# A change to a kernel

A Trainium2 kernel in raw Bass. Each change is traced through the code before it is run; then its result is given, and at the end why.

## The inputs

From the reference program:

~~~python
D_MODEL = 2048
BATCH = 1
SEQ = 256
DEPTH = 2
N_MIXERS = 2
N_RET_LAYERS = (DEPTH + 1) // 2
N_POOL_LAYERS = DEPTH // 2
EPS = 1e-6
N_RET_HEADS = 8
RET_QK_DIM = D_MODEL
RET_V_DIM = 2 * D_MODEL
RET_HEAD_QK = RET_QK_DIM // N_RET_HEADS
RET_HEAD_V = RET_V_DIM // N_RET_HEADS
RET_GATE_DIM = RET_V_DIM
RET_IN_COLS = 2 * RET_QK_DIM + RET_V_DIM + RET_GATE_DIM
RET_CHUNK = 128
ROPE_BASE = 10000.0
POOL_WIDTH = 2 * D_MODEL
POOL_WINDOWS = (2, 4, 8, 16)
POOL_GROUPS = len(POOL_WINDOWS)
POOL_GROUP_DIM = POOL_WIDTH // POOL_GROUPS
DEPTH_2 = 1
Q_BLOCK = 128
ROPE_THETA = 10000.0
NORM_EPS = 1e-6
MLA_HEADS = 8
MLA_NOPE_DIM = 128
MLA_ROPE_DIM = 64
MLA_V_DIM = 128
MLA_Q_LORA = 512
MLA_KV_LORA = 256
MLA_OUT = MLA_HEADS * MLA_V_DIM
DIFF_HEADS = 4
DIFF_HEAD_DIM = 128
DIFF_V_DIM = 2 * DIFF_HEAD_DIM
DIFF_W = DIFF_HEADS * 2 * DIFF_HEAD_DIM
DIFF_OUT = DIFF_HEADS * DIFF_V_DIM
MIX_WIDTH = MLA_OUT + DIFF_OUT
IN_WIDTH = sum(IN_SPLITS)
MEM_TOKENS = 256
X_HEADS = 4
def setup_inputs(seed=0):
    out = dict(first_inputs(seed))
    for name, value in second_inputs(seed + 1).items():
        if name != "x":
            out[name + "_2"] = value
    return out
def setup_inputs(seed=0):
    import zlib
    import numpy as np
    out = dict(_drawn_inputs(seed))
    spreads = {}
    factors = {'pool_b_grp': 5.028,
     'g_mix_2': 3.021,
     'g_q_lat_2': 8.0,
     'g_kv_lat_2': 8.0,
     'lambda_k1_2': 8.0,
     'g_diff_sub_2': 4.928,
     'g_xattn_2': 8.0,
     'g_mem_2': 8.0,
     'g_ffn_2': 4.295,
     'g_final_2': 2.738}
    for name, (base, spread) in spreads.items():
        noise = np.random.default_rng([zlib.crc32(name.encode()), seed]).standard_normal(out[name].shape)
        drawn = base * np.exp(spread * noise) if base else spread * noise
        out[name] = __import__('jax').numpy.asarray(drawn.astype(out[name].dtype))
    for name, factor in factors.items():
        out[name] = (out[name] * factor).astype(out[name].dtype)
    return out
~~~

## The kernel

This version passes the check below. Parts that the changes do not touch are left out, as marked.

~~~python
import math
from contextlib import ExitStack
import concourse.bass as bass
from concourse import mybir
import numpy as np
F32 = mybir.dt.float32
F32R = mybir.dt.float32r
I32 = mybir.dt.int32
ACT = mybir.ActivationFunctionType
ALU = mybir.AluOpType
AXX = mybir.AxisListType.X
P = 128
SEQ = 256
TT = SEQ // P
D = 2048
# ... lines 16 to 24 stand in the diff
RET_HEADS, RET_DK, RET_DV = 8, 256, 512
RET_PAIRS = RET_HEADS // 2
POOL_GROUPS, POOL_GW = 4, 1024
POOL_WINDOWS = (2, 4, 8, 16)
FFN = 5632
FC = FFN // NB
MLA_HEADS, MLA_NOPE, MLA_ROPE, MLA_V = 8, 128, 64, 128
Q_LORA, KV_LORA = 512, 256
DIFF_HEADS, DIFF_D, DIFF_V = 4, 128, 256
X_HEADS, X_D = 4, 128
LAMBDA_INIT = 0.8 - 0.6 * math.exp(-0.3 * 0)
COL_CKV, COL_DQ = Q_LORA, Q_LORA + KV_LORA + MLA_ROPE
CKV_N = KV_LORA + MLA_ROPE
G_RET, G_GN, G_POOL, G_PS, G_FN = 0, 16, 48, 64, 96
G_MIX, G_XA, G_MEM, G_FFN, G_QL, G_KVL, G_DF = 0, 16, 32, 48, 64, 68, 70
TWO_PI = 2.0 * math.pi
PI_A = 6.28125
PI_B = float(np.float32(round((TWO_PI - PI_A) * 2 ** 17) / 2 ** 17))
PI_C = float(np.float32(TWO_PI - PI_A - PI_B))
ROUND = 12582912.0
PI_SAFE = 3.1415925
class Pos:
    def __init__(self, at, i=None, step=0):
        self.at, self.i, self.step = at, i, step
    def __add__(self, n):
        return Pos(self.at + n, self.i, self.step)
    def __sub__(self, n):
        return Pos(self.at - n, self.i, self.step)
    def __mod__(self, m):
        assert self.step % m == 0
        return self.at % m
    def __floordiv__(self, m):
        assert self.step % m == 0
        return Pos(self.at // m, self.i, self.step // m)
    def value(self, times=1, plus=0):
        v = self.at * times + plus
        return v if self.i is None else self.i * (self.step * times) + v
class Steps:
    def __init__(self, eng, sem):
        self.eng, self.sem, self.pos = eng, sem, Pos(0)
    def mark(self, ins):
        ins.then_inc(self.sem, 1)
        self.pos = self.pos + 1
    def wait(self):
        self.eng.wait_ge(self.sem, self.pos.value())
    def enter(self, i, first, step):
        self.top, self.step = self.pos.at, step
        self.pos = Pos(self.top - first * step, i, step)
        self.start = self.pos.at
    def leave(self, turns):
        assert self.pos.at - self.start == self.step, (self.pos.at - self.start, self.step)
        self.pos = Pos(self.top + turns * self.step)
def build(nc, x, ret_w_in, ret_w_out, pool_w_in, pool_w_grp, pool_b_grp, pool_w_out, final_norm, mem, positions,
          w_in, w_uq, w_ukv, lambda_q1, lambda_k1, lambda_q2, lambda_k2, w_out, w_xq, w_xk, w_xv, w_xo,
          w_gate, w_up, w_down, g_final, x_turned, mem_turned, gains_a, gains_b,
          identity, ret_cos, ret_sin, decay, counts, inv_freq, out):
    with ExitStack() as ctx:
        def sb(name, shape, dt=F32):
            return ctx.enter_context(nc.sbuf_tensor(name, shape, dt))
        def sem(name):
            return ctx.enter_context(nc.semaphore(name))
        def stage(*tensors):
            with ExitStack() as st:
                made = [st.enter_context(nc.sbuf_tensor(t[0], t[1], t[2] if len(t) > 2 else F32)) for t in tensors]
            return made
        raw = sb("raw", [P, RAW, 2, 2, NB])
        hi = sb("hi", [P, HS, 2, NB], F32R)
        lo = sb("lo", [P, LS, 2, NB], F32R)
        X = sb("X", [P, TT, D])
# ... lines 94 to 100 stand in the diff
        al = sb("al", [P, 8, SEQ], F32R)
        mh, ml = stage(("mh", [P, 8, SEQ], F32R), ("ml", [P, 8, SEQ], F32R))
        lamb, invb, ang, turns, arg = stage(
            ("lamb", [P, 4, P]), ("invb", [P, 96]),
            ("ang", [P, TT, 96]), ("turns", [P, 2, TT, 96]), ("arg", [P, 2, TT, 96]))
        sb("mix_place", [P, 2 * 8 * SEQ])
        ident = sb("ident", [P, P])
        gain1 = sb("gain1", [P, P])
        gain2 = sb("gain2", [P, P])
        gain_in = sb("gain_in", [P, KT])
        gain_df = sb("gain_df", [P, 2])
        gain_cur = sb("gain_cur", [P, 8])
        cos2 = sb("cos2", [P, TT, 96])
        sin2 = sb("sin2", [P, TT, 96])
        stat = sb("stat", [P, 128])
        junk = sb("junk", [P, NB])
        krT = sb("krT", [P, 2, SEQ])
        qrp = sb("qrp", [P, 2, TT, P])
        krp = sb("krp", [P, TT, 3 * MLA_ROPE])
        SQ = stat[:, 0:8].rearrange("p (t c) -> p t c", t=TT)
        SS = stat[:, 8:10]
        MS = stat[:, 10:12]
        RS = stat[:, 12:14]
        RSK = stat[:, 14:16]
        R1 = stat[:, 16:18]
        R2 = stat[:, 18:20]
        RM = stat[:, 20:22]
        RQ = stat[:, 22:24]
        RKV = stat[:, 24:26]
        BN = stat[:, 26:38].rearrange("p (t s) -> p t s", t=TT)
        MV = stat[:, 38:46].rearrange("p (h t s) -> p h t s", h=2, t=TT)
        VR = stat[:, 46:50]
        GS = stat[:, 50:54]
        DS = stat[:, 54:62]
        DI = stat[:, 62:70]
        DR = stat[:, 70:78]
        MX = stat[:, 78:86].rearrange("p (n t) -> p n t", n=4)
        SUM = stat[:, 86:94].rearrange("p (n t) -> p n t", n=4)
        RP = stat[:, 94:102].rearrange("p (n t) -> p n t", n=4)
        RL = stat[:, 102:104]
        LSUM = stat[:, 104:106]
        LEXP = stat[:, 106:108]
        NLAM = stat[:, 108:109]
        POSF = stat[:, 110:112]
# ... lines 145 to 148 left out
        rqn, rkn, rtmp, rqT, rkT, rv, rz, rg, dec, rcs, qblk = stage(
# ... lines 150 to 162 left out
        un, pz, pg, bb, pblk, upad, wsum, wmix, cnt = stage(
# ... lines 164 to 167 left out
        dqT, dkT, wn, wtmp, dvn, dp, dpT, ckn, wblk = stage(
# ... lines 169 to 175 left out
        mp, qn, mtmp, kn, mpT = stage(
# ... lines 177 to 182 left out
        xqn, xqT, xkn, xkT, memn, xv, memT = stage(
# ... lines 184 to 193 left out
        sg, fg, gfb, fblk, fT = stage(("sg", [P, TT, NB]), ("fg", [P, TT, NB]), ("gfb", [P, D]),
                                      ("fblk", [P, TT, 4, 4 * BK]), ("fT", [P, TT * 4, 4 * BK]))
        across = [nc.dram_tensor(f"across{n}", (TT * P, 4, 4 * BK), F32).ap() for n in range(2)]
# ... lines 197 to 201 left out
        raw_landed = [sem(f"raw_landed{n}") for n in range(RAW)]
        hi_ready, lo_ready, half_used = sem("hi_ready"), sem("lo_ready"), sem("half_used")
# ... lines 204 to 218 left out
        dec_in, bb_in, cnt_in, fn_in, gf_in = sem("dec_in"), sem("bb_in"), sem("cnt_in"), sem("fn_in"), sem("gf_in")
# ... lines 220 to 261 left out
        FU, FJ, FG, FQ = OUT4_U + 4, OUT4_J + 4, OUT4_G + 2, OUT4_Q + 2
# ... lines 263 to 268 left out
        DOWN_U, DOWN_J = FU - 4 + 12 * FC, FJ - 4 + 6 * FC
# ... lines 270 to 292 left out
        def wait_job(eng, U_end):
            eng.wait_ge(half_used, U_end.value(2))
        def half_bank(c):
            return pair[(DOWN_J + c) % 2][c // 2]
        def wait_drained(eng, J):
            eng.wait_ge(drained[J % 2], (J // 2).value(plus=1))
        @block.sync
        def _(sp):
            def load(U, src, k=UK, n=NB):
                if not (U.i is None and U.at < RAW):
                    sp.wait_ge(lo_ready, U.value(2, -2 * RAW + 2))
                dst = raw[:, U % RAW].rearrange("p a b n -> p (a b) n")
                if n > NB:
                    dst = raw[:, U % RAW].rearrange("p a b n -> p a (b n)")
                sp.dma_start(dst[:, 0:k, 0:n], src).then_inc(raw_landed[U % RAW], 16)
# ... lines 308 to 334 left out
            def ret_turn(i):
                U, _, A = ret_at(i)
                first, h = i == 0, i
                for c in range(2):
# ... lines 339 to 351 left out
                    if c == 0 and not first:
                        sp.wait_ge(att_read, (A - 4).value())
# ... lines 354 to 369 left out
            def pool_turn(i):
                U, J, _, _ = pool_at(i)
                first, g = i == 0, i
                for c in range(2):
# ... lines 374 to 376 left out
                    if c == 0:
                        wait_drained(sp, J - (5 if i > 1 else 1))
                        if first:
                            sp.dma_start(cnt[:, :, :], counts.broadcast_to([P, POOL_GROUPS, PAD])).then_inc(cnt_in, 16)
# ... lines 381 to 419 left out
            def ffn_turn(i, n):
                U = ffn_at(None if n == 0 else i)[0]
                c = 0 if n == 0 else i
                if n == 0:
                    for u in range(4):
                        load(U + 2 * u, rows(w_gate[0], 512 * u, 0))
                        load(U + (2 * u + 1), rows(w_up[0], 512 * u, 0))
                        if u == 1:
                            sp.wait_ge(half_used, 2 * FU)
# ... lines 429 to 444 left out
            for j in range(4):
                load(Pos(DOWN_U + j), rows(w_down[0], (FC - 1) * NB, NB * j))
# ... lines 447 to 451 left out
                    if t == 1 and c in (1, 2):
                        sp.wait_ge(out_ready[1], c)
                    else:
                        sp.wait_ge(out_ready[0], (c + 1) if t == 0 else (5 if c == 0 else 6))
                    sp.dma_start(out_v[:, t, cols], X[:, t, cols]).then_inc(stored, 16)
            sp.wait_ge(stored, 16 * 4 * TT)
        @block.gpsimd
        def _(pool):
            def turn_across(n, blk, turned):
                pool.wait_ge(t_blocked, n + 1)
                if n >= 2:
                    pool.wait_ge(t_in, 64 * (n - 1))
                pool.dma_start(across[n % 2].rearrange("(t p) q c -> p t (q c)", p=P),
                               blk.rearrange("p t q c -> p t (q c)")).then_inc(t_out, 16)
                pool.wait_ge(t_out, 16 * (n + 1))
                for q in range(4):
                    pool.dma_start(turned[BK * q:BK * (q + 1), :, :],
                                   across[n % 2][:, q, :].rearrange("(b i) c -> i b c", i=BK)).then_inc(t_in, 16)
            def turn_stage(m, chunks=range(3)):
                for c in chunks:
                    turn_across(NX[m] + c, x_blk[m], xL[m][c])
            for i in range(RET_PAIRS):
                turn_across(ret_turned(i, 0), qblk[:, :, :, :], rqL)
                turn_across(ret_turned(i, 1), qblk[:, :, :, :], rkL)
                for hd in range(2):
                    turn_across(ret_turned(i, 2 + hd), rblk, rgT[hd])
            turn_stage(0)
            for i in range(POOL_GROUPS):
                for c in range(2):
                    turn_across(NP + 4 * i + c, pblk[:, :, :, :], unT[c])
                for c in range(2):
                    turn_across(NP + 4 * i + 2 + c, pblk[:, :, :, :], pgT[c])
            turn_stage(1)
            for j in range(4):
                turn_across(ND + j, wblk[:, :, :, :], dkL[j // 2] if j % 2 else dqL)
            turn_across(NQ, wblk[:, :, :, :], qL)
            turn_stage(2, range(4))
            turn_stage(3, range(1, 4))
            for i in range(FC):
                turn_across(NF + i, fblk[:, :, :, :], fT[:, :, :])
        @block.scalar
        def _(act):
            counted = Steps(act, squares)
            def sum_of_squares(src, n, to):
# ... lines 496 to 502 stand in the diff
                    act.wait_ge(raw_landed[U % RAW], (U // RAW).value(16, 16))
                for h in halves:
# ... lines 505 to 511 stand in the diff
                act.wait_ge(group_filled, G.value(plus=1))
                b = gbank[G % 2]
                if gain is None:
                    act.activation(dst[:, k:k + 2, :], b[:, :].rearrange("p (k s) -> p k s", k=2),
                                   ACT.Copy).then_inc(group_hi, 1)
                else:
                    act.activation(dst[:, k, :], b[:, 0:SEQ], ACT.Copy, scale=gain[:, col:col + 1])
                    act.activation(dst[:, k + 1, :], b[:, SEQ:2 * SEQ], ACT.Copy,
                                   scale=gain[:, col + 1:col + 2]).then_inc(group_hi, 1)
            def turned_high(n, turned, dst, k0):
                act.wait_ge(t_in, 64 * (n + 1))
                for k in range(4):
                    ins = act.activation(tokens_of(dst, k0 + k), rows_of(turned)[:, k], ACT.Copy,
                                         scale=gain_cur[:, k0 + k:k0 + k + 1])
                ins.then_inc(t_high, 1)
            def x_across(m, c, gain, col):
                act.wait_ge(t_in, 64 * (NX[m] + c + 1))
                for k in range(4):
                    ins = act.activation(tokens_of(xh, 4 * c + k), rows_of(xL[m][c])[:, k], ACT.Copy,
                                         scale=gain[:, col + 4 * c + k:col + 4 * c + k + 1])
                    if k % 2:
                        ins.then_inc(xt_high, 1)
                square(X, c)
            def copy_across(n, dst, turned, ready):
                act.wait_ge(t_in, 64 * (n + 1))
                act.activation(dst.rearrange("p k (b c) -> p k b c", c=BK), rows_of(turned), ACT.Copy).then_inc(ready, 1)
            def drain(J, U_end, dst, scale, func=ACT.Copy, n=NB):
                wait_job(act, U_end)
                for t in range(TT):
                    ins = act.activation(dst(t), pair[J % 2][t][:, 0:n], func, scale=scale[:, t:t + 1])
                ins.then_inc(drained[J % 2], 1)
            def square(src, c):
                for t in range(TT):
                    sum_of_squares(src[:, t, NB * c:NB * (c + 1)], NB, SQ[:, t, c:c + 1])
            def root(dst, src, n):
                act.wait_ge(inverse, n)
                act.activation(dst, src, ACT.Sqrt).then_inc(rms_ready, 1)
            def turn_two(G, c, gain, col):
                for k in range(2):
                    g = 2 * c + k
                    group_split(G + g, xh, 2 * g, gain, col + 2 * g)
                square(X, c)
            def turn_tail(U, G, gain, col, units, ahead, m=None):
# ... lines 555 to 572 left out
            for h in range(2):
                act.wait_ge(xT_in[4 - 4 * h], 16)
                given_high(xT, xh, 0, gain1, G_RET, x_high, range(2 * h, 2 * h + 2))
                split_hi(Pos(0), halves=(h,))
# ... lines 577 to 784 left out
            def drain_keys(j):
                J = Pos(MJ + 4 + j)
                act.wait_ge(half_used, 2 * (MU + 4) + j + 1)
# ... lines 788 to 814 left out
            split_hi(Pos(MU + 4), halves=(0,), across=True)
            drain_queries(3)
            split_hi(Pos(MU + 4), halves=(1,), across=True)
            drain_keys(0)
            split_hi(Pos(MU + 5), halves=(0,), across=True)
            split_hi(Pos(MU + 5), halves=(1,), across=True)
# ... lines 821 to 866 left out
            split_hi(Pos(OUT4_U + 1))
            for k in range(2):
                group_split(Pos(XLG + 4 + k), ah, 2 * k)
            for n in range(2, 12):
                split_hi(Pos(OUT4_U + n))
                if n == 3:
                    turn_two(Pos(OUT4_G), 0, gain2, G_FFN)
                if n in (6, 8, 10):
                    x_across(3, n // 2 - 2, gain2, G_FFN)
            root(RS, MS, 10)
            act.wait_ge(rms_ready, 10)
            def hidden_high(I, dst):
                act.wait_ge(t_in, (I + (NF - TF)).value(64))
                act.activation(dst[:, 0:4, :].rearrange("p k (b c) -> p k b c", c=BK),
                               rows_of(fT[:, :, :]), ACT.Copy).then_inc(t_high, 1)
            def ffn_turn(i, n):
                U, J, I, _ = ffn_at(None if n == 0 else i)
                if n == 0:
                    drain(J, U + 7, lambda t: sg[:, t, :], RS, ACT.Silu)
                    return
                for u in range(4):
                    split_hi(U + u)
                hidden_high(I, ah)
                U = U + 4
                for u in range(4):
                    split_hi(U + u)
                    if u == 1:
                        if n == 1:
                            wait_drained(act, J - 1)
                        drain(J, U, lambda t: sg[:, t, :], RS, ACT.Silu)
                U = U + 4
                if n:
                    for j in range(4):
                        split_hi(U + j)
            ffn_turn(0, 0)
            ffn_turn(1, 1)
            with act.Fori(2, FC) as i:
                ffn_turn(i, 2)
            def kept_hi(n):
                act.wait_ge(raw_landed[(DOWN_U + n) % RAW], 16 * ((DOWN_U + n) // RAW + 1))
                if n == 0:
                    act.wait_ge(half_used, 2 * (DOWN_U - 4))
                for h in range(2):
                    act.activation(hi_kept[:, 2 * n + h], raw[:, (DOWN_U + n) % RAW, h], ACT.Copy).then_inc(hi_ready, 1)
# ... lines 911 to 918 stand in the diff
                    act.wait_ge(half_summed, 4 * t + c + 1)
                    sum_of_squares(X[:, t, NB * c:NB * (c + 1)], NB, SQ[:, t, c:c + 1])
                act.wait_ge(inverse, 11 + t)
                act.activation(RS[:, t:t + 1], MS[:, t:t + 1], ACT.Sqrt).then_inc(rms_ready, 1)
            act.wait_ge(rms_ready, 12)
            act.wait_ge(x_renewed, 5)
            for c in (1, 2):
                xs = X[:, 1, NB * c:NB * (c + 1)]
                act.activation(xs, xs, ACT.Copy, scale=RS[:, 1:2]).then_inc(out_ready[1], 1)
        @block.vector
        def _(dve):
            steps = Steps(dve, dve_step)
# ... lines 931 to 941 stand in the diff
            def group_low(G, Q, dst, high, k, gain=None, col=0):
                dve.wait_ge(group_hi, Q.value(plus=1))
                b = gbank[G % 2]
                if gain is None:
                    dve.tensor_tensor(dst[:, k:k + 2, :], b[:, :].rearrange("p (k s) -> p k s", k=2),
                                      high[:, k:k + 2, :].bitcast(F32), ALU.subtract).then_inc(group_done, 1)
                else:
                    for n in range(2):
                        ins = dve.scalar_tensor_tensor(
                            dst[:, k + n, :], b[:, SEQ * n:SEQ * (n + 1)], gain[:, col + n:col + n + 1],
                            high[:, k + n, :].bitcast(F32), ALU.mult, ALU.subtract)
                    ins.then_inc(group_done, 1)
            def group_copy(G, dst):
                dve.wait_ge(group_filled, G.value(plus=1))
                dve.tensor_copy(dst, gbank[G % 2][:, :].rearrange("p (k s) -> p k s", k=2)).then_inc(group_done, 1)
            def turned_low(n, turned, dst, high, k0):
                dve.wait_ge(t_high, n + 1)
                for k in range(4):
                    ins = dve.scalar_tensor_tensor(tokens_of(dst, k0 + k), rows_of(turned)[:, k],
                                                   gain_cur[:, k0 + k:k0 + k + 1],
                                                   tokens_of(high, k0 + k).bitcast(F32), ALU.mult, ALU.subtract)
                ins.then_inc(t_low, 1)
            def x_crossed(m, c, gain, col):
                for k in range(4):
                    if k % 2 == 0:
                        dve.wait_ge(xt_high, 6 * m + 2 * c + k // 2 + 1)
                    ins = dve.scalar_tensor_tensor(tokens_of(xl, 4 * c + k), rows_of(xL[m][c])[:, k],
                                                   gain[:, col + 4 * c + k:col + 4 * c + k + 1],
                                                   tokens_of(xh, 4 * c + k).bitcast(F32), ALU.mult, ALU.subtract)
                    if k % 2:
                        ins.then_inc(xt_low, 1)
            def blocks(n, blk, src):
                if n:
                    dve.wait_ge(t_out, 16 * n)
                for t in range(TT):
                    ins = dve.transpose(blk[:, t].rearrange("p q (k c) -> p k q c", c=BK),
                                        src[:, t].rearrange("p (k q c) -> p k q c", q=4, c=BK))
                ins.then_inc(t_blocked, 1)
            def accumulate(J, U_end, c):
                wait_job(dve, U_end)
                for t in range(TT):
                    xs = X[:, t, NB * c:NB * (c + 1)]
                    ins = dve.tensor_tensor(xs, pair[J % 2][t][:, :], xs, ALU.add)
                ins.then_inc(drained[J % 2], 1)
# ... lines 986 to 1024 left out
            for h in range(2):
                given_low(xT, xl, xh, 0, gain1, G_RET, x_high, x_low, range(2 * h, 2 * h + 2))
                split_lo(Pos(0), halves=(h,))
# ... lines 1028 to 1081 left out
            def head_out(hd, A):
                b = [abank[(A + t) % 2] for t in range(TT)]
                for t in range(TT):
                    dve.wait_ge(att_filled, (A + t).value(plus=1))
# ... lines 1086 to 1095 left out
            def ret_turn(i):
# ... lines 1097 to 1156 left out
                for hd in range(2):
                    dve.wait_ge(att_filled, (A + hd).value(plus=1))
# ... lines 1159 to 1170 left out
                head_out(1, A + 4)
                then(dve.tensor_scalar(VR.rearrange("p (h t) -> p h t", h=2), MV[:, :, :, 1], EPS, None, ALU.add))
                dve.reciprocal(VR, VR).then_inc(gn_inverse, 1)
                split_lo(U + 3)
                U, J = U + 4, J + 1
                if not first:
                    for j in range(4):
                        split_lo(U + 2 * j)
                        if j == 0:
                            dve.wait_ge(gn_ready, i + 1)
                            gate(0)
                            turn_gated(i, 0)
                        split_lo(U + (2 * j + 1))
                        if j == 0:
                            wait_drained(dve, J)
                            gate(1)
                        else:
                            accumulate(J + j, U + 2 * j, j - 1)
                        if j == 1:
                            turn_gated(i, 1)
                        if last and j >= 2:
                            turned_low(TR + 2 * i + j - 2, rgT[j - 2], ml, mh, 4 * j - 8)
            for i in range(RET_PAIRS):
                ret_turn(i)
            split_lo(Pos(OUT1_U))
            split_lo(Pos(OUT1_U + 1))
            accumulate(Pos(OUT1_J - 1), Pos(OUT1_U), 3)
            turn_tail(Pos(OUT1_U), Pos(OUT1_J), Pos(OUT1_G), Pos(OUT1_Q), gain1, G_POOL, 2, 2, m=0)
            invert(2)
            def group_out(r, J, U_end, JZ):
                wait_job(dve, U_end)
                wait_drained(dve, JZ)
                for t in range(TT):
                    ins = dve.tensor_tensor(pg[:, r, t, :], pair[J % 2][t][:, :], bb[:, NB * r:NB * (r + 1)], ALU.add)
                then(ins)
                for t in range(TT):
                    ins = dve.tensor_tensor(pg[:, r, t, :], pg[:, r, t, :], pz[:, r, t, :], ALU.mult)
                ins.then_inc(drained[J % 2], 1)
            def window(i, c, s):
                if s == 0:
                    dve.wait_ge(u_landed, 2 * i + c + 1)
                    if i or c:
                        dve.wait_ge(m_low, 2 * i + c)
                src, to, shift = (upad if s == 0 else (wsum, wmix)[(s - 1) % 2]), (wsum, wmix)[s % 2], 1 << s
# ... lines 1215 to 1220 stand in the diff
                                       cnt[:, i, :].unsqueeze(1).broadcast_to([P, 4, PAD]), ALU.mult))
                dve.tensor_tensor(to[:, :, near], to[:, :, near], upad[:, :, near], ALU.subtract).then_inc(m_mixed, 1)
            def mixed_low(i, c):
                dve.wait_ge(m_high, 2 * i + c + 1)
                dve.tensor_tensor(ml[:, 4 * c:4 * c + 4, :], mixed_of(i)[:, :, PAD:],
                                  mh[:, 4 * c:4 * c + 4, :].bitcast(F32), ALU.subtract).then_inc(m_low, 1)
            def turn_group(i, c, J):
                wait_drained(dve, J)
                blocks(NP + 4 * i + c, pblk, un[:, c])
            def turn_mixed(i, c, J):
                wait_drained(dve, J)
                blocks(NP + 4 * i + 2 + c, pblk, pg[:, c])
            def pool_turn(i):
                U, J, G, Q = pool_at(i)
                first, last = i == 0, i == POOL_GROUPS - 1
                if not first:
                    split_lo(U)
                    split_lo(U + 1)
                    if i == 1:
                        group_out(1, J - 1, U, J - 3)
                        turn_mixed(0, 1, J - 1)
                    else:
                        accumulate(J - 1, U, 3)
                    split_lo(U + 2)
                    split_lo(U + 3)
                    turned_low(TP + 2 * i - 2, pgT[0], al, ah, 0)
                U = U + 4
                split_lo(U)
                split_lo(U + 1)
                if not first:
                    turned_low(TP + 2 * i - 1, pgT[1], al, ah, 4)
                turn_group(i, 0, J)
                split_lo(U + 2)
                split_lo(U + 3)
                U = U + 4
                for u in range(4):
                    split_lo(U + u)
                    if u == 2:
                        turn_group(i, 1, J + 1)
                    if u >= 2:
                        for s in range(2 * (u - 2), min(2 * (u - 2) + 2, i + 1)):
                            window(i, 0, s)
                U, J = U + 4, J + 4
                for u in range(4):
                    split_lo(U + u)
                    if u == 0:
                        mix(i, 0)
                    if u == 1:
                        mixed_low(i, 0)
                    if 1 <= u <= 2:
                        for s in range(2 * (u - 1), min(2 * (u - 1) + 2, i + 1)):
                            window(i, 1, s)
                    if u == 3:
                        mix(i, 1)
                U = U + 4
                split_lo(U)
                mixed_low(i, 1)
                split_lo(U + 1)
                U = U + 2
                split_lo(U)
                split_lo(U + 1)
                then(dve.tensor_copy(gain_cur[:, :], gain1[:, bass.ds(i * 8 + G_PS, 8)]))
                dve.wait_ge(bb_in, 16 * (i + 1))
                group_out(0, J, U, J - 2)
                turn_mixed(i, 0, J)
                U = U + 2
                if not first:
                    for j in range(4):
                        split_lo(U + 2 * j)
                        split_lo(U + (2 * j + 1))
                        if j == 0:
                            group_out(1, J + 1, U, J - 1)
                            turn_mixed(i, 1, J + 1)
                        else:
# ... lines 1295 to 1301 stand in the diff
                pool_turn(i)
            split_lo(Pos(OUT2_U))
            split_lo(Pos(OUT2_U + 1))
            accumulate(Pos(OUT2_J - 1), Pos(OUT2_U), 3)
            turn_tail(Pos(OUT2_U), Pos(OUT2_J), Pos(OUT2_G), Pos(OUT2_Q), gain_in, 0, 2, 2, m=1)
            split_lo(Pos(WU + 4))
            invert(3)
            split_lo(Pos(WU + 5))
            dve.wait_ge(rms_ready, 3)
            dve.wait_ge(fn_in, 16)
            for c in range(4):
                for t in range(TT):
                    xs = X[:, t, NB * c:NB * (c + 1)]
                    ins = dve.scalar_tensor_tensor(xs, xs, R1[:, t:t + 1], fnb[:, NB * c:NB * (c + 1)], ALU.mult, ALU.mult)
                ins.then_inc(x_renewed, 1)
            split_lo(Pos(WU + 6))
            invert(4)
            split_lo(Pos(WU + 7))
            dve.wait_ge(rms_ready, 4)
            dve.tensor_tensor(RS, R1, R2, ALU.mult).then_inc(rs_both, 1)
            def rope2(src, tiles, n, half, c0, tmp, dst=None):
                T = tiles.stop - tiles.start
                v = src.rearrange("p t n (a c) -> p t n a c", a=2)
                w = v if dst is None else dst.rearrange("p t n (a c) -> p t n a c", a=2)
                m = [tmp[:, s, 0:T * n * 2 * half].rearrange("p (t n a c) -> p t n a c", t=T, a=2, c=half) for s in range(2)]
                for s, table in enumerate((cos2, sin2)):
                    cs = table[:, tiles, c0:c0 + half].unsqueeze(2).broadcast_to([P, T, n, half])
                    for a in range(2):
                        ins = dve.tensor_tensor(m[s][:, :, :, a], v[:, :, :, a], cs, ALU.mult)
                then(ins)
                dve.tensor_tensor(w[:, :, :, 0], m[0][:, :, :, 0], m[1][:, :, :, 1], ALU.subtract)
                return dve.tensor_tensor(w[:, :, :, 1], m[0][:, :, :, 1], m[1][:, :, :, 0], ALU.add)
            def rope_block(j, t):
                if t == 0:
                    wait_drained(dve, Pos(WJ + j))
                if j or t:
                    dve.wait_ge(w_roped, 2 * j + t)
                src = wn[:, j % 2].rearrange("p t (n c) -> p t n c", n=4)
                rope2(src[:, t:t + 1], slice(t, t + 1), 4, 64, 0, wtmp).then_inc(w_roped, 1)
            def turn_rope_block(j):
                dve.wait_ge(w_roped, 2 * j + 2)
                blocks(ND + j, wblk, wn[:, j % 2])
            def softmax_max(A, n, scale):
                dve.wait_ge(att_filled, A + 1)
# ... lines 1346 to 1445 left out
            split_lo(Pos(MU + 4), halves=(0,), across=True)
# ... lines 1447 to 1449 left out
            split_lo(Pos(MU + 4), halves=(1,), across=True)
            split_lo(Pos(MU + 5), halves=(0,), across=True)
            rope_queries(2)
            split_lo(Pos(MU + 5), halves=(1,), across=True)
# ... lines 1454 to 1540 left out
            def hidden_blocks(I):
                dve.wait_ge(t_out, (I + (NF - TF)).value(16))
# ... lines 1543 to 1546 left out
            def hidden_low(I, dst, high):
                dve.wait_ge(t_high, I.value())
# ... lines 1549 to 1564 left out
                    else:
                        accumulate(J - 1, U, 3)
                    split_lo(U + 2)
                    split_lo(U + 3)
                    hidden_low(I, al, ah)
                U = U + 4
                for u in range(4):
                    split_lo(U + u)
                    if u == 1:
                        wait_drained(dve, J)
                U, J = U + 4, J + 1
                if n:
                    split_lo(U)
                    hidden(J, U)
                    split_lo(U + 1)
                    wait_drained(dve, J)
                    hidden_blocks(I)
                    for j in range(1, 4):
                        if j > 1:
                            split_lo(U + j)
                        accumulate(J + j, U + j, j - 1)
            ffn_turn(0, 0)
            ffn_turn(1, 1)
            with dve.Fori(2, FC) as i:
                ffn_turn(i, 2)
            def kept_lo(n):
                for h in range(2):
                    dve.wait_ge(hi_ready, 2 * (DOWN_U + n) + h + 1)
                    dve.tensor_tensor(lo_kept[:, 2 * n + h], raw[:, (DOWN_U + n) % RAW, h],
                                      hi_kept[:, 2 * n + h].bitcast(F32), ALU.subtract).then_inc(lo_ready, 1)
            def add_half(t, c):
                dve.wait_ge(half_done, 4 * t + c + 1)
                xs = X[:, t, NB * c:NB * (c + 1)]
                dve.tensor_tensor(xs, half_bank(c)[:, :], xs, ALU.add).then_inc(half_summed, 1)
            def invert_half(t):
                dve.wait_ge(squares, SQUARES[10] + 4 * t + 4)
                then(dve.tensor_reduce(SS[:, t:t + 1], SQ[:, t, :], AXX, ALU.add))
                then(dve.tensor_scalar(TOP[:, t:t + 1], SS[:, t:t + 1], 1.0 / D, EPS, ALU.mult, ALU.add))
                dve.reciprocal(MS[:, t:t + 1], TOP[:, t:t + 1]).then_inc(inverse, 1)
            def norm_half(t, c):
                xs = X[:, t, NB * c:NB * (c + 1)]
                dve.scalar_tensor_tensor(xs, xs, RS[:, t:t + 1], gfb[:, NB * c:NB * (c + 1)],
                                         ALU.mult, ALU.mult).then_inc(out_ready[0], 1)
            kept_lo(0)
# ... lines 1609 to 1617 stand in the diff
            invert_half(0)
            dve.wait_ge(gf_in, 16)
            dve.wait_ge(rms_ready, 11)
            norm_half(0, 0)
            norm_half(0, 1)
            add_half(1, 1)
            norm_half(0, 2)
            norm_half(0, 3)
            add_half(1, 2)
            dve.wait_ge(squares, SQUARES[10] + 7)
            for c in range(2):
                xs = X[:, 1, NB * c:NB * (c + 1)]
                dve.tensor_tensor(xs, xs, gfb[:, NB * c:NB * (c + 1)], ALU.mult)
            add_half(1, 3)
            xs = X[:, 1, 2 * NB:3 * NB]
            dve.tensor_tensor(xs, xs, gfb[:, 2 * NB:3 * NB], ALU.mult).then_inc(x_renewed, 1)
            invert_half(1)
            dve.wait_ge(rms_ready, 12)
            dve.wait_ge(x_renewed, 5)
            xs = X[:, 1, 0:NB]
            dve.tensor_scalar(xs, xs, RS[:, 1:2], None, ALU.mult).then_inc(out_ready[0], 1)
            norm_half(1, 3)
        @block.tensor
        def _(pe):
            def unit(U, J, oh, ol, k0, start=False, stop=False, n=NB, groups=None, filled=group_done, halves=(0, 1)):
                if start and not (J.i is None and J.at < 2):
                    pe.wait_ge(drained[J % 2], (J // 2).value())
                for h in halves:
                    if groups is not None:
                        pe.wait_ge(filled, (groups[h] if isinstance(groups, tuple) else groups + h).value(plus=1))
                    H = U.at * 2 + h
                    first, last = start and h == halves[0], stop and h == halves[-1]
                    pe.wait_ge(hi_ready, U.value(2, h + 1))
                    for k in range(2):
                        for t in range(TT):
                            kt, ts = k0 + 2 * h + k, slice(P * t, P * (t + 1))
                            o, w = pair[J % 2][t][:, 0:n], hi[:, H % HS, k, 0:n]
                            pe.matmul(o, oh[:, kt, ts], w, start=first and k == 0, stop=False)
                            pe.matmul(o, ol[:, kt, ts], w, start=False, stop=False)
                    pe.wait_ge(lo_ready, U.value(2, h + 1))
                    for k in range(2):
                        for t in range(TT):
                            kt, ts = k0 + 2 * h + k, slice(P * t, P * (t + 1))
                            ins = pe.matmul(pair[J % 2][t][:, 0:n], oh[:, kt, ts], lo[:, H % LS, k, 0:n],
                                            start=False, stop=last and k == 1)
                    ins.then_inc(half_used, 1)
            def group_free(G):
                if not (G.i is None and G.at < 2):
                    pe.wait_ge(group_done, G.value(plus=-1))
            def att_free(A):
                if A.at >= 2:
                    pe.wait_ge(att_read, A.value(plus=-1))
# ... lines 1670 to 1701 left out
            def ret_turn(i):
# ... lines 1703 to 1720 left out
                for j in range(2):
                    for u in range(4):
                        unit(U + u, J, xh, xl, 4 * u, start=u == 0, stop=u == 3)
                        if u == 2 - j:
                            wait_drained(pe, JV - 2 + j)
                            if j == 0:
                                pe.wait_ge(att_read, (A + 2).value())
# ... lines 1728 to 1891 left out
            for j in range(4):
                h = j % 2
                unit(Pos(MU + 4 + j // 2), Pos(MJ + 4 + j), mh, ml, 4 - 2 * h, start=True, stop=True, halves=(h,))
# ... lines 1895 to 1957 left out
            unit(Pos(XVU), Pos(XJ + 2), *of_memory(0), start=True, halves=(0,))
            wait_drained(pe, Pos(XJ + 1))
            turn_block(Pos(XQ_G), lambda t: xqn[:, t, :])
            unit(Pos(XVU), Pos(XJ + 2), *of_memory(0), halves=(1,))
# ... lines 1962 to 1986 left out
            def ffn_turn(i, n):
# ... lines 1988 to 2000 left out
                if n:
                    pe.wait_ge(t_low, I.value())
# ... lines 2003 to 2008 left out
            def half_unit(t, c):
                U, ts, o = DOWN_U + c, slice(P * t, P * (t + 1)), half_bank(c)[:, :]
# ... lines 2011 to 2014 left out
                for h in range(2):
                    H = 2 * c + h if c < 2 else (2 * U + h) % HS
                    wh, wl = (hi_kept[:, H], lo_kept[:, H]) if c < 2 else (hi[:, H], lo[:, H])
# ... lines 2018 to 2082 left out
~~~

## The check

Each version is built for the chip and then run in the instruction-level simulator with its race detector on. The run must end, and the outputs must be finite and agree with the reference within bounds. A version can fail by a data race, a semaphore race, a deadlock, NaN or inf, wrong values, a read of memory that it has not written, or a refusal by the build. The simulator fills memory that was never written with NaN and refuses most reads of bytes that still belong to an earlier tile.

## Change 1, to the kernel above

~~~diff
--- before.py
+++ after.py
@@ -16,9 +16,9 @@
 KT = D // P
 NB = 512
 UK = 4
-RAW = 4
-HS = 4
-LS = 4
+RAW = 2
+HS = 6
+LS = 6
 BK = 32
 PAD = 16
 EPS = 1e-6
@@ -94,7 +94,7 @@
         xh, xl = stage(("xh", [P, KT, SEQ], F32R), ("xl", [P, KT, SEQ], F32R))
         qnT, qrT, knT, vm = stage(("qnT", [P, 8, SEQ]), ("qrT", [P, 4, SEQ]), ("knT", [P, 8, SEQ]),
                                   ("vm", [P, TT, 1024]))
-        hi_kept, lo_kept = stage(("hi_kept", [P, HS, 2, NB], F32R), ("lo_kept", [P, LS, 2, NB], F32R))
+        hi_kept, lo_kept = stage(("hi_kept", [P, 4, 2, NB], F32R), ("lo_kept", [P, 4, 2, NB], F32R))
         sb("operand_place", [P, 2 * KT * SEQ])
         xT, = stage(("xT", [P, KT, SEQ]))
         ah = sb("ah", [P, 8, SEQ], F32R)
@@ -496,7 +496,7 @@
                 if counted.pos.at:
                     counted.wait()
                 counted.mark(act.activation(junk[:, 0:n], src, ACT.Square, accum_out=to))
-            def split_hi(U, n=NB, halves=(0, 1), across=False, back=HS):
+            def split_hi(U, n=NB, halves=(0, 1), across=False):
                 if U.i is None and U.at == 0:
                     act.wait_ge(raw_first, 16)
                 else:
@@ -505,7 +505,7 @@
                     if U.i is None and U.at == 0 and h == 1:
                         act.wait_ge(raw_landed[0], 16)
                     if not (U.i is None and U.at * 2 + h < HS):
-                        act.wait_ge(half_used, U.value(2, h - back + 1))
+                        act.wait_ge(half_used, U.value(2, h - HS + 1))
                     src = raw[:, U % RAW, :, h, :] if across else raw[:, U % RAW, h, :, 0:n]
                     act.activation(hi[:, (U.at * 2 + h) % HS, :, 0:n], src, ACT.Copy).then_inc(hi_ready, 1)
             def group_split(G, dst, k, gain=None, col=0):
@@ -911,8 +911,8 @@
             kept_hi(0)
             hidden_high(Pos(TF + FC), mh)
             kept_hi(1)
-            split_hi(Pos(DOWN_U + 2), back=HS + 4)
-            split_hi(Pos(DOWN_U + 3), back=HS + 4)
+            split_hi(Pos(DOWN_U + 2))
+            split_hi(Pos(DOWN_U + 3))
             act.activation(stat[:, 109:110], VR[:, 0:1], ACT.Sqrt)
             for t in range(TT):
                 for c in range(4):
@@ -931,11 +931,11 @@
             def then(ins):
                 steps.mark(ins)
                 steps.wait()
-            def split_lo(U, n=NB, halves=(0, 1), across=False, back=LS):
+            def split_lo(U, n=NB, halves=(0, 1), across=False):
                 for h in halves:
                     dve.wait_ge(hi_ready, U.value(2, h + 1))
                     if not (U.i is None and U.at * 2 + h < LS):
-                        dve.wait_ge(half_used, U.value(2, h - back + 1))
+                        dve.wait_ge(half_used, U.value(2, h - LS + 1))
                     src = raw[:, U % RAW, :, h, :] if across else raw[:, U % RAW, h, :, 0:n]
                     dve.tensor_tensor(lo[:, (U.at * 2 + h) % LS, :, 0:n], src,
                                       hi[:, (U.at * 2 + h) % HS, :, 0:n].bitcast(F32), ALU.subtract).then_inc(lo_ready, 1)
@@ -1215,6 +1215,8 @@
                 then(dve.tensor_tensor(to[:, :, PAD:], src[:, :, PAD:], src[:, :, PAD - shift:PAD + SEQ - shift], ALU.add))
             def mix(i, c):
                 total, to, near = (wsum, wmix)[i % 2], mixed_of(i), slice(PAD, 2 * PAD)
+                if i == 0 and c == 0:
+                    dve.wait_ge(cnt_in, 16)
                 dve.scalar_tensor_tensor(to[:, :, 2 * PAD:], total[:, :, 2 * PAD:], 1.0 / POOL_WINDOWS[i],
                                          upad[:, :, 2 * PAD:], ALU.mult, ALU.subtract)
                 then(dve.tensor_tensor(to[:, :, near], total[:, :, near],
@@ -1295,7 +1297,6 @@
                             accumulate(J + (1 + j), U + 2 * j, j - 1)
                         if last and j >= 2:
                             turned_low(TP + 2 * i + j - 2, pgT[j - 2], ml, mh, 4 * j - 8)
-            dve.wait_ge(cnt_in, 16)
             for tile in (upad, wsum, wmix):
                 dve.memset(tile[:, :, 0:PAD], 0.0)
             for i in range(POOL_GROUPS):
@@ -1609,9 +1610,9 @@
             hidden_low(Pos(TF + FC), ml, mh)
             kept_lo(1)
             accumulate(Pos(DOWN_J - 1), Pos(DOWN_U), 3)
-            split_lo(Pos(DOWN_U + 2), back=LS + 4)
+            split_lo(Pos(DOWN_U + 2))
             add_half(0, 0)
-            split_lo(Pos(DOWN_U + 3), back=LS + 4)
+            split_lo(Pos(DOWN_U + 3))
             for c in range(1, 4):
                 add_half(0, c)
             add_half(1, 0)
~~~

### Trace

1. Hunks in order.
 - Constants: `RAW` 4→2, `HS` and `LS` 4→6. Touches `raw`, `hi`, `lo`, every `% RAW`, `% HS`, `% LS`, and the waits built from them.
 - `hi_kept`, `lo_kept`: first free size written as 4 instead of `HS`/`LS`.
 - `split_hi`: parameter `back` removed, wait becomes `h - HS + 1`.
 - End of ACT: `split_hi(DOWN_U + 2)` and `(DOWN_U + 3)` lose `back=HS + 4`.
 - `split_lo`: the same removal with `LS`.
 - `mix`: `dve.wait_ge(cnt_in, 16)` added for i = 0, c = 0.
 - Before the pool loop: the old `cnt_in` wait removed, ahead of the three memsets.
 - End of DVE: the two `split_lo` calls lose `back=LS + 4`.

2. Space. A `raw` slot is 2·2·512·4 = 8192 bytes per partition, so two fewer slots free 16384. A `hi` or `lo` slot is 2·512·4 = 4096, so two more in each add 16384. The net is zero. `hi_kept` and `lo_kept` keep 4 slots, which was the old value. No space question remains.

3. Do the ring indices survive a ring of six in the dynamic loop? `(U.at * 2 + h) % HS` uses `U.at` without checking the step. The printed dynamic loop is `Fori(2, FC)` in the FFN, with FC = 5632/512 = 11. `DOWN_U = FU - 4 + 12 * FC` gives 12 units per turn, hence 24 halves per turn. 24 % 6 = 0, so slots repeat in each turn. For `raw`, 12 % 2 = 0 satisfies the asserts in `Pos`. PE uses `H % HS` and `H % LS` from the same U. Closed by the step of 12.

4. Raw ring. `load` waits `lo_ready` at 2U - 2·2 + 2 = 2U - 2, which is both low halves of unit U - 2. The DVE increments it after reading both `raw` and `hi`, so ACT's read is covered through `hi_ready`. Landing: unit U waits `(U // 2)·16 + 16` on `raw_landed[U % 2]`. For U = 2 that is 32 on semaphore 0. A second load into that slot is issued only after the first has been consumed, so its increments cannot fill the earlier wait. Closed.

5. Ordinary operand rings. Half H is written to slot H % 6 after `half_used >= H - 5`, meaning half H - 6 was consumed. First trip: H = 0..5 without a wait. H = 6 (U = 3, h = 0) waits 1. Middle: H = 100 waits 95. PE increments once per half on its last matmul, and the Trainium skill says matmuls complete in program order. A split unit such as `MU + 4` keeps halves in order on ACT, DVE and PE: h = 0 then h = 1. Closed for units that pass through the ring.

6. `cnt`. SP issues its DMA in `pool_turn(0)`, after `wait_drained(sp, J - 1)`. Does the moved wait cover the reader? The only printed reader is `mix`, at `cnt[:, i, :]`. The first call is `mix(0, 0)`, and later calls follow on the same queue. One DMA gives 16. Closed for the reader. With a two-unit raw ring, a wait on DVE ahead of the pool's `split_lo` calls could have stopped SP at a load ahead of the `cnt` DMA, so the new place also removes a cycle.

7. Do the memsets of `upad`, `wsum`, `wmix` lose an order they needed? Before them DVE has run `accumulate(OUT1_J - 1, OUT1_U, 3)`, which waits `half_used` for all earlier PE units, then `turn_tail` and `invert(2)`. `turned_low` waited `t_high` for ACT's read of `rgT`. `blocks` for the next stage waits `t_out` for the previous block's DMA. The overlays themselves are left out. No printed reader of the retention tiles remains open. The pad columns are read by `window` only after many waits, as they were.

8. SP's other DMAs under a shorter ring. `fn_in` is waited on after `split_lo(WU + 5)`, and `gf_in` after all loads are consumed. SP's lines for `fn` are left out. The last loads `DOWN_U + 2` and `+ 3` need `lo_ready` 2·DOWN_U + 2 and + 4, supplied by `kept_lo(0)` and `kept_lo(1)`, which both increment `lo_ready`. Those DVE lines precede `split_lo(DOWN_U + 2)`. Closed as far as printed.

9. The kept tail. Let D2 = 2·DOWN_U. Halves D2..D2+3 go to `hi_kept`/`lo_kept`, not to the ring. `DOWN_U + 2` is halves D2+4 and D2+5. Their waits are `half_used >= D2 - 1` and `>= D2`; the ring's earlier occupants are D2-2 and D2-1. Exact, and met once PE ends unit `DOWN_U - 1`.

10. `DOWN_U + 3` is halves D2+6 and D2+7. The waits are now D2+1 and D2+2. The old `back=8` gave D2-1 and D2 at most. The new values require `half_used` to count past the last ordinary unit. Who increments it there? The printed increment is in `unit`, once per half, so it stands at D2 after unit `DOWN_U - 1`. The tail uses `half_unit`, which reads `hi_kept` and the ring. Its printed consumer is `dve.wait_ge(half_done, 4 * t + c + 1)`, one count per (t, c) on another semaphore. The increment lines of `half_unit` are left out.

11. Does anything printed need `half_used` above D2? `accumulate(Pos(DOWN_J - 1), Pos(DOWN_U), 3)` waits exactly D2. `kept_hi` waits 2·(DOWN_U - 4). `add_half` uses `half_done` only. No printed wait or increment carries the count past D2, and a separate counter would be redundant if `half_used` rose through the tail.

12. Consequence on the printed counts. ACT issues `split_hi(DOWN_U + 3)` and waits D2+1; the count stays at D2. DVE does `add_half(0, 0)`, then `split_lo(DOWN_U + 3)` waits for `hi_ready` 2·(DOWN_U + 3) + 1, which ACT never gives. PE can finish (0,0), (0,1), (0,2), then needs unit `DOWN_U + 3` for (0,3). ACT, DVE and PE stand still, and SP waits on `out_ready`. Were `half_unit` to increment `half_used` per half, (0,0) would supply D2+1 and D2+2 and the tail would run.

13. Weighing. The rings, the space, `raw` and `cnt` close. The tail's slot data are safe, since the wait is later than the true occupant needs. The one fault is the unsatisfied count at `DOWN_U + 3`, certain on every schedule if `half_used` belongs to `unit` alone, as the printed increments show. The hidden end of `half_unit` leaves some doubt. The forecast is a hang near the end.

Verdict before the run: it deadlocks (chance of passing: 35 in 100).

### Result

The version deadlocked.

~~~text
DeadlockException: Deadlock detected!
simulate(): machine quiescent with 33 timeline(s) still parked — deadlock:
  core 0 I-18172: parked on SemWait { wait: SyncWait { sync_type: semaphore, id: 102, ant_name: Some("hi_ready"), wait_mode: sem_ge_imm, wait_value: Some(883), wait_reg: None }, receive_overhead_ns: 29 }
  core 0 I-18269: parked on SemWait { wait: SyncWait { sync_type: semaphore, id: 96, ant_name: Some("barrier_Pool_Activation_PE_DVE_SP_gather"), wait_mode: sem_ge_imm, wait_value: Some(4), wait_reg: None }, receive_overhead_ns: 8 }
  core 0 I-3928: parked on SemWait { wait: SyncWait { sync_type: semaphore, id: 104, ant_name: Some("half_used"), wait_mode: sem_ge_imm, wait_value: Some(877), wait_reg: None }, receive_overhead_ns: 8 }
~~~

## Trying a fix

Steps 10 and 12 found this. With D2 = 876, `half_used` 877 is ACT's D2 + 1 wait in `split_hi(Pos(DOWN_U + 3))`, and `hi_ready` 883 is that unit's D2 + 7. Four kept halves skip the ring, so the previous occupants are `2 * HS` back; `split_lo` repeats the slip.

~~~diff
--- before.py
+++ after.py
@@ -497,5 +497,5 @@
                     counted.wait()
                 counted.mark(act.activation(junk[:, 0:n], src, ACT.Square, accum_out=to))
-            def split_hi(U, n=NB, halves=(0, 1), across=False):
+            def split_hi(U, n=NB, halves=(0, 1), across=False, back=HS):
                 if U.i is None and U.at == 0:
                     act.wait_ge(raw_first, 16)
@@ -506,5 +506,5 @@
                         act.wait_ge(raw_landed[0], 16)
                     if not (U.i is None and U.at * 2 + h < HS):
-                        act.wait_ge(half_used, U.value(2, h - HS + 1))
+                        act.wait_ge(half_used, U.value(2, h - back + 1))
                     src = raw[:, U % RAW, :, h, :] if across else raw[:, U % RAW, h, :, 0:n]
                     act.activation(hi[:, (U.at * 2 + h) % HS, :, 0:n], src, ACT.Copy).then_inc(hi_ready, 1)
@@ -913,5 +913,5 @@
             kept_hi(1)
             split_hi(Pos(DOWN_U + 2))
-            split_hi(Pos(DOWN_U + 3))
+            split_hi(Pos(DOWN_U + 3), back=2 * HS)
             act.activation(stat[:, 109:110], VR[:, 0:1], ACT.Sqrt)
             for t in range(TT):
@@ -932,9 +932,9 @@
                 steps.mark(ins)
                 steps.wait()
-            def split_lo(U, n=NB, halves=(0, 1), across=False):
+            def split_lo(U, n=NB, halves=(0, 1), across=False, back=LS):
                 for h in halves:
                     dve.wait_ge(hi_ready, U.value(2, h + 1))
                     if not (U.i is None and U.at * 2 + h < LS):
-                        dve.wait_ge(half_used, U.value(2, h - LS + 1))
+                        dve.wait_ge(half_used, U.value(2, h - back + 1))
                     src = raw[:, U % RAW, :, h, :] if across else raw[:, U % RAW, h, :, 0:n]
                     dve.tensor_tensor(lo[:, (U.at * 2 + h) % LS, :, 0:n], src,
@@ -1613,5 +1613,5 @@
             split_lo(Pos(DOWN_U + 2))
             add_half(0, 0)
-            split_lo(Pos(DOWN_U + 3))
+            split_lo(Pos(DOWN_U + 3), back=2 * LS)
             for c in range(1, 4):
                 add_half(0, c)
~~~

Halves 882 and 883 fall in slots 0 and 1, last used by 870 and 871, so the waits become 871 and 872. Both are satisfied after unit `DOWN_U + 2` waited for 876. Halves 880 and 881 keep their exact waits of 875 and 876. No space changes. The earlier program already ran to this tail, so the remaining risk is a fault in the left-out end of PE or SP, which seems small. Chance of passing: 90 in 100.

The patched version passed the check.

The run confirms that the tail now ends and the check passes; the patched version was not run on a chip. The patch cures the fault. It makes the waits exact, with no added order, and keeps the rings of six, the two-unit `raw` ring and the moved `cnt_in` wait. The `hi` and `lo` hunks were not tested apart. No other printed place needs mending.

## Why change 1 failed

A slot's wait has to count at least the half that really occupied it last, and its count must be one that is reached without the wait having passed. This follows from the code: by the ring's spacing slot 882 % 6 = 0 would have held half 876 last, but that half goes to `hi_kept`, so half 870 is the occupant and count 871 is enough. Before the change, `back=HS + 4` over a ring of four skipped the kept halves and waited for 875 and 876, which ordinary units supply. A chip would hang too: the Trainium skill's page on hangs lists unsatisfiable semaphore waits as a cause.

The trace in hindsight. Steps 10 to 12 decided it: the wait of D2 + 1 against a count that ends at D2. Step 9's finding that `DOWN_U + 2` waits exactly D2 - 1 and D2 holds, and the patched version leaves that call without `back`. Steps 10 to 13 rested on `half_unit`'s left-out increments; the result settles that doubt, since the count D2 + 1 was never reached. Step 7 also leaned on left-out overlays; the patched version keeps the moved `cnt_in` wait and the memsets, and passed the simulator.

To carry over. When a ring's depth changes and some units bypass the ring, recompute each later slot's true last occupant by hand, and check that the count waited for covers that occupant and is supplied by instructions that do not themselves depend on the wait.
